# A change to a kernel

A Trainium2 kernel in raw Bass for eight cores. Each change is traced through the code before it is run; then its result is given, and at the end why.

## The inputs

From the reference program:

~~~python
D_MODEL = 1024
BATCH = 8
SEQ = 2048
DEPTH = 4
DEC_BATCH = 128
DEC_SEQ = 4
PAST_LEN = 16384
PAGE_SIZE = 128
N_AB = (DEPTH + 1) // 2
N_C = DEPTH // 2
D_POOL = D_MODEL // 2
POOL_WINDOWS = (2, 4, 8, 16)
N_POOL_GROUPS = len(POOL_WINDOWS)
POOL_GROUP = D_POOL // N_POOL_GROUPS
POOL_HIST = max(POOL_WINDOWS) - 1
D_GMLP = D_MODEL // 2
GMLP_CHUNK = 128
H_GMLP = 4
GMLP_HEAD = D_GMLP // H_GMLP
D_IN_AB = D_POOL + 2 * D_GMLP
D_MIX_AB = D_POOL + D_GMLP
D_CONV = D_MODEL
CONV_WIDTH = 31
CONV_HIST = CONV_WIDTH - 1
D_FF = 4 * D_MODEL
EPS = 1e-6
kernel_name = 'pool_gmlp_conformer_hybrid_step'
def setup_inputs(seed: int = 0) -> dict:
    key = jax.random.key(seed)
    ks = jax.random.split(key, 24)
    f32 = jnp.float32
    def nrm(k, shape, s):
        return s * jax.random.normal(k, shape, f32)
    return {
        'x_prompt': nrm(ks[0], (BATCH, SEQ, D_MODEL), 1.0),
        'x_sample': nrm(ks[1], (DEC_BATCH, DEC_SEQ, D_MODEL), 1.0),
        'state_pool': nrm(ks[2], (N_AB, DEC_BATCH, POOL_HIST, D_POOL), 1.0),
        'state_conv': nrm(ks[3], (N_C, DEC_BATCH, CONV_HIST, D_CONV), 0.5),
        'norm_mix': 1.0 + nrm(ks[4], (DEPTH, D_MODEL), 0.02),
        'norm_ffn': 1.0 + nrm(ks[5], (DEPTH, D_MODEL), 0.02),
        'norm_final': 1.0 + nrm(ks[6], (D_MODEL,), 0.02),
        'ab_w_in': nrm(ks[7], (N_AB, D_MODEL, D_IN_AB), D_MODEL ** -0.5),
        'ab_pool_w': nrm(ks[8], (N_AB, N_POOL_GROUPS, POOL_GROUP, POOL_GROUP), POOL_GROUP ** -0.5),
        'ab_pool_scale': 1.0 + nrm(ks[9], (N_AB, D_POOL), 0.02),
        'ab_ln_g': 1.0 + nrm(ks[10], (N_AB, D_GMLP), 0.02),
        'ab_ln_b': nrm(ks[11], (N_AB, D_GMLP), 0.02),
        'ab_ws': nrm(ks[12], (N_AB, H_GMLP, GMLP_CHUNK, GMLP_CHUNK), GMLP_CHUNK ** -0.5),
        'ab_bs': 1.0 + nrm(ks[13], (N_AB, H_GMLP, GMLP_CHUNK), 0.02),
        'ab_w_out': nrm(ks[14], (N_AB, D_MIX_AB, D_MODEL), D_MIX_AB ** -0.5),
        'c_w_pw1': nrm(ks[15], (N_C, D_MODEL, 2 * D_CONV), D_MODEL ** -0.5),
        'c_w_dw': nrm(ks[16], (N_C, CONV_WIDTH, D_CONV), CONV_WIDTH ** -0.5),
        'c_b_dw': nrm(ks[17], (N_C, D_CONV), 0.02),
        'c_ln_g': 1.0 + nrm(ks[18], (N_C, D_CONV), 0.02),
        'c_ln_b': nrm(ks[19], (N_C, D_CONV), 0.02),
        'c_w_pw2': nrm(ks[20], (N_C, D_CONV, D_MODEL), D_CONV ** -0.5),
        'ffn_w1': nrm(ks[21], (DEPTH, D_MODEL, D_FF), D_MODEL ** -0.5),
        'ffn_w2': nrm(ks[22], (DEPTH, D_FF, D_MODEL), D_FF ** -0.5),
    }
~~~

## The kernel

This version passes the check below. Parts that the changes do not touch are left out, as marked.

~~~python
import numpy as np
import concourse.bass as bass
import concourse.mybir as mybir
from concourse.bass_utils import run_bass_kernel_spmd
F32 = mybir.dt.float32
BF16 = mybir.dt.bfloat16
U8 = mybir.dt.uint8
AF = mybir.ActivationFunctionType
ALU = mybir.AluOpType
NCORES = 8
D = 1024
SEQ = 2048
NS = 64
NSEQ = 16
NTOK = SEQ + NS
# ... lines 16 to 19 left out
NB = 64
# ... lines 21 to 41 left out
    def up(self, key, by=1):
        self.n += by
        self.points[key] = self.n
        return self.sem, by
    def at(self, key):
        return self.sem, self.points.get(key, 0) if self.points.get("counting") else self.points[key]
# ... lines 48 to 51 left out
    def wait_ge(self, sem, val):
        if val > self.seen.get(sem.name, 0):
            self.seen[sem.name] = val
            self.e.wait_ge(sem, val)
# ... lines 56 to 64 left out
        before = self.freed.get(b)
# ... lines 66 to 71 left out
TILES = [Tile(512 * t, 512) for t in range(4)] + [Tile(SEQ, NS)]
def write_program(tables):
# ... lines 74 to 78 left out
    xT = din("xT", [D, NTOK])
    spT = din("spT", [2, 512, NSEQ, 15])
    sp_tm = din("sp_tm", [2, NSEQ, 15, 512])
    scP = din("scP", [2, 128, NB, 4, NSEQ])
    wP_d = din("wP", [2, 128, NB, ND * 8])
# ... lines 84 to 98 left out
    w_pw2_d = din("c_w_pw2", [2, D, D])
    w1_d = din("ffn_w1", [DEPTH, D, 4 * D])
    w2_d = din("ffn_w2", [DEPTH, 4 * D, D])
    yT = dout("yT", [D, NTOK])
    npp = dout("npp", [2, 512, 15])
    nps_old = dout("nps_old", [2, NSEQ, 11, 512])
    nps_new = dout("nps_new", [2, 512, NS])
    ncp = dout("ncp", [2, 128, 8, 32])
    ncs_old = dout("ncs_old", [2, NSEQ, 26, D])
    ncs_new = dout("ncs_new", [2, 128, 8, NS])
    gv = dout("gv", [2, NS, 512])
    PE, ACT, DVE, POOL, SP = (Engine(e) for e in (nc.tensor, nc.scalar, nc.vector, nc.gpsimd, nc.sync))
    def signal(name):
        return Signal(nc, name, tables.setdefault(name, {"counting": True}))
    d_const, d_blk = signal("d_const"), signal("d_blk")
    d_x = [signal("d_x%d" % i) for i in range(6)]
    d_abp, d_ws, d_hist, d_st, d_gv, d_old = (signal(n) for n in ("d_abp", "d_ws", "d_hist", "d_st", "d_gv", "d_old"))
    d_lnbc = signal("d_lnbc")
    d_w = [[signal("d_w%d_%d" % (s, j)) for j in range(2)] for s in range(4)]
    d_hc, d_shs, d_gl, d_pw2, d_sos = (signal(n) for n in ("d_hc", "d_shs", "d_gl", "d_pw2", "d_sos"))
    d_wP = [signal("d_wP%d" % j) for j in range(2)]
    d_sh = [[signal("d_sh%d_%d" % (c, j)) for j in range(2)] for c in range(8)]
    d_ev = [signal("d_ev%d" % j) for j in range(NEV)]
    d_y = signal("d_y")
    ssum = signal("ssum")
    hacc, oacc = signal("hacc"), signal("oacc")
    vacc, aacc, uacc, macc, gacc, pacc, rsum = (signal(n) for n in ("vacc", "aacc", "uacc", "macc", "gacc", "pacc", "rsum"))
    sacc, cacc, conv, lsum, csum = (signal(n) for n in ("sacc", "cacc", "conv", "lsum", "csum"))
    squared, logged, rooted = signal("squared"), signal("logged"), signal("rooted")
    relued, vgelu, acopied, ugelu, vlog, vroot, pmixed = (
        signal(n) for n in ("relued", "vgelu", "acopied", "ugelu", "vlog", "vroot", "pmixed"))
    sigm, stgs, convw, convsq, meansq, silued, clog, croot = (
        signal(n) for n in ("sigm", "stgs", "convw", "convsq", "meansq", "silued", "clog", "croot"))
    warmed = signal("warmed")
    ready, added, normed, hid, xnew = (signal(n) for n in ("ready", "added", "normed", "hid", "xnew"))
    vstat, vnorm, pooledr, gpart, gated = (signal(n) for n in ("vstat", "vnorm", "pooledr", "gpart", "gated"))
    glu, built, cvcopy, cstat, cnorm, csamp = (signal(n) for n in ("glu", "built", "cvcopy", "cstat", "cnorm", "csamp"))
    halo, summed, zeroed = signal("halo"), signal("summed"), signal("zeroed")
    def sb(name, shape, dt=F32):
        return nc.alloc_sbuf_tensor(name, list(shape), dt)
    X = sb("X", [128, 8, NTOK])
    A = sb("A", [128, 8 * NTOK], BF16)
    Av = A[:].rearrange("p (c t) -> p c t", t=NTOK)
# ... lines 142 to 144 left out
    mean_b = sb("mean_b", [128, 128], BF16)
    blk8 = sb("blk8_sb", [128, 16, 8], BF16)
    eps_t, warm = sb("eps_t", [128, 1]), sb("warm", [128, 1])
    n_rt, s_rt = sb("n_rt", [128, 512]), sb("s_rt", [128, NS])
    WORKB = 40960
    work = sb("work", [128, WORKB], U8)
    psum = nc.alloc_psum_tensor("psum", [128, 8, 512], F32)
    banks = Banks()
# ... lines 153 to 183 left out
    pw2 = wview(0, [8, D], BF16)
    gluP = A[:, 0:NB * GC].rearrange("p (b s) -> p b s", s=GC)
    gsP = wview(16384, [NB, ND, NSEQ], BF16)
    gl, hs_s = wview(26624, [8, NS], F32), wview(28672, [8, NS], BF16)
    stg_s = wview(29696, [8, 4, NSEQ], BF16)
    sgs = [wview(30720 + 2048 * j, [512], F32) for j in range(2)]
    csv = wview(26624, [NB, NSEQ], F32)
# ... lines 191 to 196 left out
    Ds, rs_s = wview(20480, [8, NS], F32), wview(24576, [NS], F32)
    cvb_s, sqb_s = wview(22528, [8, NS], BF16), wview(23552, [8, NS], BF16)
# ... lines 199 to 207 left out
    PSS = 3
    def ps_mean(t):
        return 4 + 2 * (t % 2)
    def ps_sq(t):
        return 5 + 2 * (t % 2)
# ... lines 213 to 215 left out
    def late_norm(l):
        return AB_NORMS[l][4][0] if l % 2 == 0 else ("f", l, 1)
# ... lines 218 to 240 left out
    def norm_dst(key):
# ... lines 242 to 244 left out
        return Av[:, :, t.x0:t.x0 + t.n]
# ... lines 246 to 249 left out
    def x_ready(key, half=1):
        kind, l, t = key
        if kind == "f":
            return xnew.at(("p", l, t, 7))
        if kind == "y":
            return xnew.at(last_x(DEPTH, t))
        if l == 0:
            return d_x[half if t == 0 else t + 1].at("x")
        return xnew.at(last_x(l, t))
    def oct_(ap):
        return ap.rearrange("p (s q) -> p q s", q=8)
    def by8(ap):
        return ap.rearrange("p (q s) -> p q s", q=8)
    def smp(ap):
# ... lines 264 to 269 stand in the diff
    def last_x(l, t):
        return ("o", l - 1, 3, t, 7)
    def sp_program():
        xv = xT.rearrange("(c p) t -> p c t", p=128)
        for h in range(2):
            SP.e.dma_start(out=X[:, 4 * h:4 * h + 4, 0:512], in_=xv[:, 4 * h:4 * h + 4, 0:512]).then_inc(*d_x[h].up("x", 16))
        SP.e.dma_start(out=pcols[:], in_=pcols_d).then_inc(*d_const.up("pcols", 16))
# ... lines 277 to 300 left out
        for l in (1, 3):
            SP.wait_ge(*d_gl.at((l, "p")))
        SP.wait_ge(*d_old.at(3))
    def sp_ab_params(l):
        i = l // 2
        if l > 0:
            SP.wait_ge(*csum.at(("p", l - 1, 4, 7)))
        for dst, src in ((Cst, bs_d[i].partition_broadcast(128)), (maskT, maskT_d), (bdmask, bdmask_d),
                         (invcnt, invcnt_d)):
            SP.e.dma_start(out=dst, in_=src).then_inc(*d_abp.up(l, 16))
    def sp_ab(l):
        i = l // 2
        SP.e.dma_start(out=nps_old[i], in_=sp_tm[i, :, 4:15, :]).then_inc(*d_old.up(l, 16))
        SP.wait_ge(*vnorm.at((l, 3, 3)))
        SP.e.dma_start(out=lng_bc, in_=lng_d[i].partition_broadcast(128)).then_inc(*d_lnbc.up(l, 16))
        SP.e.dma_start(out=lnb_bc, in_=lnb_d[i].partition_broadcast(128)).then_inc(*d_lnbc.up(l, 16))
        SP.wait_ge(*acopied.at((l, 3, 3)))
        with nc.allow_non_contiguous_dma(reason="small rows of state and history"):
# ... lines 319 to 327 left out
        SP.e.dma_start(out=nps_new[i].rearrange("(c p) t -> p c t", p=128), in_=a_cmp).then_inc(*d_st.up((l, "s"), 16))
        SP.wait_ge(*vnorm.at((l, 4, "gv")))
        SP.e.dma_start(out=gv[i], in_=vf[:NS, 0, :]).then_inc(*d_gv.up(l, 16))
    def sp_c(l):
        i = l // 2
        SP.e.dma_start(out=ncs_old[i], in_=sc_tm[i, :, 4:30, :]).then_inc(*d_old.up(l, 16))
        SP.wait_ge(*glu.at((l, 4, 7)))
        SP.e.dma_start(out=ncs_new[i], in_=gl).then_inc(*d_gl.up((l, "s"), 16))
        SP.wait_ge(*stgs.at(l))
        SP.wait_ge(*zeroed.at((l, "new")))
        with nc.allow_non_contiguous_dma(reason="16 new columns"):
            for q in range(4):
                for ii in range(8):
                    SP.e.dma_start(out=gsP[q:128:8, ii:NB:8, 4, :],
# ... lines 342 to 350 stand in the diff
                SP.wait_ge(*cacc.at((l, 3, 7)))
            if blk == 32:
                for cc in range(8):
                    SP.wait_ge(*d_sh[cc][0].at((l, NSH - 1)))
# ... lines 355 to 360 stand in the diff
                for ii in range(8):
                    SP.e.dma_start(out=Ds[16 * ii:16 * ii + 16, :, 16 * r:16 * r + 16], in_=csv[r:128:8, ii:NB:8, :]
                                   ).then_inc(*d_sos.up(l, 16))
    def load(page, j, key, dst, src):
        POOL.e.dma_start(out=dst, in_=src).then_inc(*d_w[page][j].up(key, 16))
    def load_w1(l, q):
        p, wv = w1_page(l, q), w1_d[l].rearrange("(kc p) n -> p kc n", p=128)
# ... lines 368 to 373 left out
    def load_va(l, j):
        wv = w_in_d[l // 2].rearrange("(kc p) n -> p kc n", p=128)
        lo = 1024 if j == 0 else 0
        load(VA, j, (l, "va"), rview(VA, 4096 * j, 8, 512), wv[:, :, lo:lo + 512])
    def load_u(l):
        wv = w_in_d[l // 2].rearrange("(kc p) n -> p kc n", p=128)
        load(U, 0, (l, "u"), rview(U, 0, 8, 512), wv[:, :, 512:1024])
        load(U, 1, (l, "u"), rview(U, 4096, 4, 128), pool_w_d[l // 2].rearrange("g c d -> c g d"))
    def load_out(l):
        load(OUT, 0, (l, "out"), rview(OUT, 0, 8, D), w_out_d[l // 2].rearrange("(kc p) n -> p kc n", p=128))
    def load_pw1(l, j):
        load(PW1[j], 0, (l, "pw1"), rview(PW1[j], 0, 8, D),
             w_pw1_d[l // 2].rearrange("(kc p) n -> p kc n", p=128)[:, :, j * D:(j + 1) * D])
    def pool_program():
# ... lines 388 to 394 left out
        POOL.e.dma_start(out=blk8[:], in_=blk8_d.rearrange("p (c r) -> p c r", r=8)).then_inc(*d_blk.up("blk", 16))
        for l in range(DEPTH):
# ... lines 397 to 405 left out
            else:
                POOL.wait_ge(*silued.at((l, 3, 3)))
                load_w1(l, 0)
                POOL.wait_ge(*silued.at((l, 3, 5)))
                load_w2(l, 0)
                POOL.wait_ge(*silued.at((l, 3, 7)))
# ... lines 412 to 436 left out
    def pool_ws(l):
        i = l // 2
        if l > 0:
            POOL.wait_ge(*csum.at(("p", l - 1, 4, 7)))
        POOL.e.dma_start(out=wmT, in_=wsT_d[i].rearrange("h s t -> s h t")).then_inc(*d_ws.up(l, 16))
        POOL.e.dma_start(out=wmTs, in_=wsTs_d[i].rearrange("h s t -> s h t")).then_inc(*d_ws.up(l, 16))
    def pool_ab(l):
        if l > 0:
            POOL.wait_ge(*csum.at(("p", l - 1, 4, 7)))
        POOL.e.memset(a_ext[:, :, 0:15], 0.0).then_inc(*halo.up((l, 0)))
        for T in range(5):
# ... lines 448 to 451 left out
            for g in range(4):
# ... lines 453 to 464 left out
                for step in range(g + 1):
# ... lines 466 to 472 left out
                    POOL.e.tensor_tensor(out=sl(dst, lo, L), in0=sl(cur, lo, L), in1=sl(cur, lo - sh, L - sh), op=ALU.add
# ... lines 474 to 478 left out
    def shuffle_in(eng, j, l, c, i0, i1):
        eng.wait_ge(*glu.at((l, 3, c)))
# ... lines 481 to 484 left out
        POOL.e.dma_start(out=wPs[c % 2], in_=wP_d[l // 2, :, 8 * c:8 * c + 8, :]).then_inc(*d_wP[c % 2].up((l, c), 16))
    def pool_c(l):
# ... lines 487 to 489 left out
        POOL.wait_ge(*d_gv.at(l - 1))
        POOL.e.memset(gsP[:, :, 4, :], 0.0).then_inc(*zeroed.up((l, "new")))
        POOL.e.memset(gluP[:, :, 0:HALO], 0.0).then_inc(*zeroed.up((l, "halo")))
# ... lines 493 to 508 stand in the diff
        pe_norm(("a", 0, 0))
        for l in range(DEPTH):
            (pe_ab if l % 2 == 0 else pe_c)(l)
            pe_ffn(l)
    def pe_take(key, sig, point, b=None):
        b, before = banks.take(key, (sig, point), b)
        if before:
            PE.wait_ge(*before[0].at(before[1]))
        return b
    def pe_norm(key):
        n = TILES[key[2]].n
        b = pe_take(("n",) + key, logged, key)
        PE.wait_ge(*added.at(key))
        PE.e.matmul(psum[:, b, :n], lhsT=ones_b[:], rhs=norm_dst(key)[:, 0, :], start=True, stop=True).then_inc(*ssum.up(key))
    def mm8(out, lhs, rhs):
        for k in range(8):
            ins = PE.e.matmul(out, lhsT=lhs(k), rhs=rhs(k), start=(k == 0), stop=(k == 7), skip_group_check=True)
        return ins
    def pe_project(acc, key, w, ti):
        t = TILES[ti]
        for o in range(8):
            if ti < 4 or o == 0:
                b = pe_take(key + (o if ti < 4 else 7,), xnew, key + (o if ti < 4 else 7,))
            cols = psum[:, b, :] if ti < 4 else smp(psum[:, b, :])[:, o, :]
            ins = mm8(cols, lambda k: w[:, k, o * 128:(o + 1) * 128], lambda k: Av[:, k, t.x0:t.x0 + t.n])
            if ti < 4 or o == 7:
                ins.then_inc(*acc.up(key + (o,)))
    def pe_ffn(l):
        def hidden(q, ti):
            t, p, key = TILES[ti], w1_page(l, q), ffn_norm(l, q, ti)
            w1 = rview(p, 0, 8, 1024)
# ... lines 540 to 545 stand in the diff
                if ti < 4 or j == 0:
                    b = pe_take(("h", l, q, ti, j if ti < 4 else 7), hid, (l, q, ti, j if ti < 4 else 7))
                if j % 4 == 0:
                    PE.wait_ge(*d_w[p][j // 4].at((l, "w1", q)))
                    PE.wait_ge(*normed.at(("f", l, ti, 7)))
                cols = psum[:, b, :] if ti < 4 else smp(psum[:, b, :])[:, j, :]
                ins = mm8(cols, lambda k: w1[:, k, j * 128:(j + 1) * 128], lambda k: Av[:, k, t.x0:t.x0 + t.n])
                if ti < 4 or j == 7:
                    ins.then_inc(*hacc.up((l, q, ti, j)))
        def outer(q, ti, key=None):
# ... lines 556 to 560 left out
            for o in range(8):
                if key and o == 5:
                    pe_norm(key)
                point = ("o", l, q, ti, o if ti < 4 else 7)
                if ti < 4 or o == 0:
                    b = pe_take(point, xnew, point)
                cols = psum[:, b, :] if ti < 4 else smp(psum[:, b, :])[:, o, :]
                ins = mm8(cols, lambda k: w2[:, k, o * 128:(o + 1) * 128], lambda k: hb[:, k, :t.n])
                if ti < 4 or o == 7:
                    ins.then_inc(*oacc.up(point))
# ... lines 571 to 580 left out
        if l == DEPTH - 1:
            pe_norm(("y", l, 3))
            pe_norm(("y", l, 4))
    def pe_ab_gate(l, T):
        PE.wait_ge(*vnorm.at((l, T, 3 if T < 4 else "z")))
        for hd in range(4):
            if T < 4:
                b = pe_take(("g", l, T, hd), gpart, (l, T, hd))
                for k2 in range(4):
                    ins = PE.e.matmul(psum[:, b, 128 * k2:128 * k2 + 128], lhsT=zb[:, k2, hd * 128:(hd + 1) * 128],
                                      rhs=wmT[:, hd, :], start=(k2 == 0), stop=(k2 == 3), skip_group_check=True)
                ins.then_inc(*gacc.up((l, T, hd)))
# ... lines 593 to 595 left out
            ins = PE.e.matmul(smp(psum[:, b, :])[:, hd, :], lhsT=zb[:NS, 0, hd * 128:(hd + 1) * 128], rhs=wmTs[:, hd, :],
                              start=(hd == 0), stop=(hd == 3), skip_group_check=True)
            if hd == 3:
                ins.then_inc(*gacc.up((l, 4, 3)))
    def pe_ab_mix(l, T):
        t, pw = TILES[T], rview(U, 4096, 4, 128)
        PE.wait_ge(*d_w[U][1].at((l, "u")))
        for g in range(4):
# ... lines 604 to 606 left out
            ins = PE.e.matmul(psum[:, b, :] if T < 4 else smp(psum[:, b, :])[:, g, :], lhsT=pw[:, g, :],
                              rhs=Av[:, g, t.x0:t.x0 + t.n], start=True, stop=True, skip_group_check=True)
            ins.then_inc(*macc.up((l, T, g)))
    def pe_ab(l):
        w_v, w_a, w_u = rview(VA, 0, 8, 512), rview(VA, 4096, 8, 512), rview(U, 0, 8, 512)
        def four(acc, name, freed, T, w, mix=False):
            t = TILES[T]
            for c in range(4):
                if mix and c == 2 and T < 4:
                    pe_ab_mix(l, T - 1)
                if T < 4:
                    b = pe_take((name, l, T, c), freed, (l, T, c))
                elif c == 0:
                    b = pe_take((name, l, 4, 3), freed, (l, "cmp") if freed is acopied else (l, 4, 3))
                cols = psum[:, b, :] if T < 4 else smp(psum[:, b, :])[:, c, :]
                ins = mm8(cols, lambda k: w[:, k, c * 128:(c + 1) * 128], lambda k: Av[:, k, t.x0:t.x0 + t.n])
                if T < 4 or c == 3:
                    ins.then_inc(*acc.up((l, T, c)))
            if mix and T == 4:
                pe_ab_mix(l, 3)
        def proj(ti, key=None):
# ... lines 628 to 659 left out
    def pe_c(l):
        w_c, w_s = rview(PW1[0], 0, 8, D), rview(PW1[1], 0, 8, D)
        for ti in MIXT:
            t, h = TILES[ti], norm_dst(("c", l, ti))
            for c in range(8):
                if ti in C_NORM and c == 5:
                    pe_norm(("c", l, C_NORM[ti]))
                if ti < 4:
                    b1 = pe_take(("c", l, ti, c), glu, (l, ti, c) if ti < 3 else (l, "new", c))
                    b2 = pe_take(("s", l, ti, c), sigm, (l, ti, c))
                elif c == 0:
                    b1 = pe_take(("c", l, 4, 7), glu, (l, 4, 7))
                    b2 = pe_take(("s", l, 4, 7), sigm, (l, 4, 7))
# ... lines 673 to 677 left out
                ins = mm8(o2, lambda k: w_s[:, k, c * 128:(c + 1) * 128], lambda k: h[:, k, :])
                if ti < 4 or c == 7:
                    ins.then_inc(*sacc.up((l, ti, c)))
                ins = mm8(o1, lambda k: w_c[:, k, c * 128:(c + 1) * 128], lambda k: h[:, k, :])
                if ti < 4 or c == 7:
                    ins.then_inc(*cacc.up((l, ti, c)))
        def sums(c, pair):
            for t in pair:
                if c == 0:
                    pe_take(("lm", l, t), cnorm, (l, t, 3, "mean"), ps_mean(t))
                    pe_take(("lq", l, t), cstat, (l, t), ps_sq(t))
                PE.wait_ge(*cvcopy.at((l, t, c)))
                PE.e.matmul(psum[:, ps_mean(t), :], lhsT=mean_b[:], rhs=cvb[t % 2], start=(c == 0), stop=(c == 7),
                            skip_group_check=True)
                PE.wait_ge(*convsq.at((l, t, c)))
                PE.e.matmul(psum[:, ps_sq(t), :], lhsT=mean_b[:], rhs=sqb[t % 2], start=(c == 0), stop=(c == 7),
                            skip_group_check=True).then_inc(*lsum.up((l, t, c)))
        PE.wait_ge(*zeroed.at((l, "halo")))
        PE.wait_ge(*d_hc.at(l))
        PE.wait_ge(*d_shs.at(l))
        for blk in range(NB):
            c = blk // 8
            if blk % 8 == 0:
                PE.wait_ge(*d_sh[c][0].at((l, NSH - 1)))
# ... lines 702 to 719 stand in the diff
        def group(t, o, b=None):
            b = pe_take(("p", l, t, o), xnew, ("p", l, t, o), b)
# ... lines 722 to 738 stand in the diff
                PE.wait_ge(*convsq.at((l, "s")))
                for x, src in ((0, cvb_s), (1, sqb_s)):
                    for c in range(8):
# ... lines 742 to 755 stand in the diff
        act_squares(("a", 0, 0), 1)
        act_root(("a", 0, 0))
        for l in range(DEPTH):
            (act_ab if l % 2 == 0 else act_c)(l)
            act_ffn(l)
    def act_squares(key, half):
        t = TILES[key[2]]
        lo, hi = (4 * half, 4 * half + 4) if t.n == 512 else (0, 8)
        if half and t.n < 512:
            return
        ACT.wait_ge(*x_ready(key, half))
# ... lines 767 to 770 left out
    def act_log(key):
# ... lines 772 to 775 left out
        ACT.e.activation(out=norm_rt(key)[:, :n], in_=psum[:, banks.of[("n",) + key], :n], func=AF.Ln, scale=1.0 / D,
# ... lines 777 to 783 left out
    def act_ffn(l):
        evictions = [(q, ti, j) for q in range(4) for ti in range(5) for j in (range(8) if ti < 4 else [7])]
        for n, (q, ti, j) in enumerate(evictions):
# ... lines 787 to 789 left out
                ACT.wait_ge(*gated.at((l, 3, 3)))
            if n >= 2:
                ACT.wait_ge(*hid.at((l,) + evictions[n - 2]))
            ACT.e.activation(out=rbs[n % 2], in_=psum[:, banks.of["h", l, q, ti, j], :], func=AF.Relu
# ... lines 794 to 800 stand in the diff
                    act_squares(key, 0)
                if j == 1 or ti == 4:
                    act_squares(key, 1)
                if j == 7:
# ... lines 805 to 811 left out
    def act_ab_mix(l, T):
        t = TILES[T]
        for g in range(4):
            ACT.wait_ge(*macc.at((l, T, g)))
            ps = psum[:, banks.of["m", l, T, g], :] if T < 4 else smp(psum[:, banks.of["m", l, 4, 3], :])[:, g, :]
            ACT.e.activation(out=Av[:, g, t.x0:t.x0 + t.n], in_=ps, func=AF.Identity, scale=pc(PC_PSCALE + l // 2 * 4 + g)
                             ).then_inc(*pmixed.up((l, T, g)))
    def act_ab(l):
        ACT.wait_ge(*d_const.at("pcols"))
        def gelu_u(T):
            for c in range(4) if T < 4 else [3]:
# ... lines 823 to 827 left out
                if T < 4:
                    out, ps = u[:, c, :], psum[:, banks.of["u", l, T, c], :]
                else:
                    out, ps = u_s, smp(psum[:, banks.of["u", l, 4, 3], :])[:, 0:4, :]
                ACT.e.activation(out=out, in_=ps, func=AF.Gelu).then_inc(*ugelu.up((l, T, c)))
        for T in range(5):
# ... lines 834 to 839 left out
            for k2 in range(ns):
# ... lines 841 to 843 left out
                ACT.e.activation(out=vf[:m, k2, :], in_=psum[:m, banks.of["v", l, T, k2], :], func=AF.Gelu
# ... lines 845 to 879 left out
    def act_c(l):
        i = l // 2
        n = 0
        for ti in MIXT:
            for c in range(8) if ti < 4 else [7]:
                if ti in C_NORM:
                    key = "c", l, C_NORM[ti]
                    if c == 0:
                        if ti in (1, 2):
                            ACT.wait_ge(*cacc.at((l, ti - 1, 7)))
# ... lines 890 to 892 left out
                if n >= 2:
                    ACT.wait_ge(*glu.at(gates[n - 2]))
                ps, sg = psum[:, banks.of["s", l, ti, c], :], sgs[n % 2]
                ACT.e.activation(out=by8(sg) if ti < 4 else sg, in_=oct_(ps) if ti < 4 else ps, func=AF.Sigmoid
                                 ).then_inc(*sigm.up((l, ti, c)))
                gates = (gates if n else []) + [(l, ti, c) if ti < 3 or ti == 4 else (l, "new", c)]
# ... lines 899 to 901 left out
            if ti == 4:
                ACT.wait_ge(*glu.at((l, 4, 7)))
                ACT.e.activation(out=stg_s, in_=gl.rearrange("p c (s q) -> p c q s", q=4), func=AF.Copy
                                 ).then_inc(*stgs.up(l))
        def squares(c, pair):
            for t in pair:
                if c or t >= 2:
                    ACT.wait_ge(*lsum.at((l, t, c - 1) if c else (l, t - 2, 7)))
                ACT.e.activation(out=by8(sqb[t % 2]), in_=cv(c, t), func=AF.Square).then_inc(*convsq.up((l, t, c)))
        for blk in range(NB):
            ACT.wait_ge(*conv.at((l, blk | 1)))
            if blk >= NEV:
                ACT.wait_ge(*d_ev[blk % NEV].at((l, blk - NEV)))
            else:
# ... lines 916 to 926 stand in the diff
                ACT.wait_ge(*cnorm.at((l, t - 2, 3)))
            ACT.e.activation(out=rs[t % 2], in_=psum[:, ps_mean(t), :], func=AF.Square).then_inc(*meansq.up((l, t)))
        def roots(tiles):
            for t in tiles:
                ACT.wait_ge(*cstat.at((l, t)))
                ACT.e.activation(out=rs[t % 2], in_=rs[t % 2], func=AF.Ln, bias=eps_t[:, 0:1]).then_inc(*clog.up((l, t)))
            for t in tiles:
                ACT.wait_ge(*clog.at((l, t)))
                ACT.e.activation(out=rs[t % 2], in_=rs[t % 2], func=AF.Exp, scale=-0.5).then_inc(*croot.up((l, t)))
        def silu(t, c):
            ACT.wait_ge(*cnorm.at((l, t, c // 2)))
            ACT.e.activation(out=by8(Av[:, c, 512 * t:512 * t + 512]), in_=cv(c, t), func=AF.Silu,
                             scale=pc(PC_CLG + 8 * i + c), bias=pc(PC_CLB + 8 * i + c)).then_inc(*silued.up((l, t, c)))
        def preload(func, key):
            if len(key) > 1:
                ACT.wait_ge(*warmed.at(key[1]))
# ... lines 943 to 957 stand in the diff
        for c in range(8):
            silu(2, c)
        ACT.wait_ge(*d_sos.at(l))
        ACT.e.activation(out=sqb_s, in_=Ds, func=AF.Square).then_inc(*convsq.up((l, "s")))
        act_squares(("f", l, 0), 0)
        act_squares(("f", l, 0), 1)
        for c in range(8):
            silu(3, c)
        ACT.wait_ge(*lsum.at((l, "s")))
        b = banks.of["ls", l]
        ACT.e.activation(out=rs_s, in_=psum[:, b, 0:NS], func=AF.Square).then_inc(*meansq.up((l, "s")))
        ACT.wait_ge(*cstat.at((l, "s", "var")))
        ACT.e.activation(out=rs_s, in_=rs_s, func=AF.Ln, bias=eps_t[:, 0:1]).then_inc(*clog.up((l, "s")))
        act_log(("f", l, 0))
        ACT.wait_ge(*clog.at((l, "s")))
        ACT.e.activation(out=rs_s, in_=rs_s, func=AF.Exp, scale=-0.5).then_inc(*croot.up((l, "s")))
# ... lines 974 to 980 stand in the diff
    def dve_program():
        DVE.e.memset(ones_b[:], 1.0).then_inc(*ready.up("ones"))
        DVE.e.memset(mean_b[:], 1.0 / D).then_inc(*ready.up("mean"))
        DVE.e.memset(eps_t[:], EPS).then_inc(*ready.up("eps"))
        dve_add_chunks(("a", 0, 0))
        DVE.wait_ge(*d_const.at("pcols"))
        for c in range(8):
            dve_apply(("a", 0, 0), c)
# ... lines 989 to 995 left out
        DVE.e.tensor_tensor(out=wmT, in0=wmT, in1=maskT.unsqueeze(1).to_broadcast([128, 4, 128]), op=ALU.mult
                            ).then_inc(*ready.up(("wmT", l)))
        DVE.e.tensor_tensor(out=wmTs, in0=wmTs, in1=bdmask.unsqueeze(1).to_broadcast([64, 4, 64]), op=ALU.mult
                            ).then_inc(*ready.up(("ws", l)))
    def dve_add_chunks(key):
        sq = norm_dst(key)
        DVE.wait_ge(*squared.at(key + (8,)))
        for w in (4, 2, 1):
            if w < 4:
                DVE.wait_ge(*added.at(key + (2 * w,)))
            DVE.e.tensor_tensor(out=sq[:, 0:w, :], in0=sq[:, 0:w, :], in1=sq[:, w:2 * w, :], op=ALU.add
                                ).then_inc(*added.up(key + (w,) if w > 1 else key))
    def dve_apply(key, c):
        t = TILES[key[2]]
        out, x, r = norm_dst(key)[:, c, :], X[:, c, t.x0:t.x0 + t.n], norm_rt(key)
        if key[0] == "y":
            out = x
        DVE.wait_ge(*rooted.at(key))
        DVE.e.scalar_tensor_tensor(out=out, in0=x, scalar=pc(norm_gain(key) + c), in1=r, op0=ALU.mult, op1=ALU.mult
                                   ).then_inc(*normed.up(key + (c,)))
    def dve_add(sig, key, ti):
        t, o = TILES[ti], key[-1]
        DVE.wait_ge(*sig.at(key))
        ps = psum[:, banks.of[key], :]
# ... lines 1020 to 1023 left out
        if sig is csum:
# ... lines 1025 to 1027 left out
        DVE.e.tensor_tensor(out=x, in0=ps, in1=x, op=ALU.add).then_inc(*xnew.up(key))
    def dve_ffn(l):
        def outer(q, ti, key=None):
            if q == 0:
                DVE.wait_ge(*xnew.at(("p", l, ti, 7)))
            else:
                DVE.wait_ge(*xnew.at(("o", l, q - 1, ti, 7)))
            for o in range(8) if ti < 4 else [7]:
                if key:
                    dve_apply(key, o)
                dve_add(oacc, ("o", l, q, ti, o), ti)
        n = 0
        for q in range(4):
            for ti in range(5):
                t, key = TILES[ti], ffn_norm(l, q, ti)
                hb = hids[(5 * q + ti) % 2]
                for j in range(8) if ti < 4 else [7]:
                    DVE.wait_ge(*relued.at((l, q, ti, j)))
                    if q or ti > 1:
                        m = 5 * q + ti - 2
                        DVE.wait_ge(*oacc.at(("o", l, m // 5, m % 5, 7)))
                    DVE.e.tensor_tensor(out=hb[:, j, :] if ti < 4 else hb[:, :, :NS],
                                        in0=psum[:, banks.of["h", l, q, ti, j], :] if ti < 4 else smp(psum[:, banks.of["h", l, q, ti, j], :]),
# ... lines 1051 to 1057 stand in the diff
                        dve_add_chunks(key)
                if key and ti == 4:
                    dve_add_chunks(key)
                if q == 0 and ti == 0 and l % 2 == 0:
# ... lines 1062 to 1064 left out
                if key and ti == 4:
                    for c in range(8):
                        dve_apply(key, c)
# ... lines 1068 to 1070 left out
        if l == DEPTH - 1:
            for t in (3, 4):
                dve_add_chunks(("y", l, t))
            for t in (3, 4):
                for c in range(8):
                    dve_apply(("y", l, t), c)
    def dve_ab_gate(l, T):
        i, t = l // 2, TILES[T]
        for hd in range(4):
            DVE.wait_ge(*gacc.at((l, T, hd if T < 4 else 3)))
            DVE.wait_ge(*ready.at(("cst", l)))
            if T < 4:
                ps, cst, out = psum[:, banks.of["g", l, T, hd], :].rearrange("p (k t) -> p k t", t=128), Cst[:, hd, :], tmp
                cst, out = cst.unsqueeze(1).to_broadcast([128, 4, 128]), tmp.rearrange("p (k t) -> p k t", t=128)
                to, uu = tmp, u[:, hd, :]
            else:
                ps = smp(psum[:, banks.of["g", l, 4, 3], :])[:, hd, :].rearrange("p (s j) -> p s j", j=4)
# ... lines 1088 to 1093 left out
            DVE.e.scalar_tensor_tensor(out=out, in0=ps, scalar=pc(PC_GLG + 4 * i + hd), in1=cst, op0=ALU.mult, op1=ALU.add
# ... lines 1095 to 1098 left out
            DVE.e.tensor_tensor(out=Av[:, 4 + hd, t.x0:t.x0 + t.n], in0=to, in1=uu, op=ALU.mult
# ... lines 1100 to 1123 left out
    def dve_ab(l):
        i = l // 2
        for T in range(5):
# ... lines 1127 to 1145 left out
            if T == 4:
# ... lines 1147 to 1150 left out
                DVE.e.scalar_tensor_tensor(out=vf[:m, 0, :], in0=vf[:m, 0, :], scalar=vr[:m, 0:1], in1=lnb_bc[:m, :],
                                           op0=ALU.mult, op1=ALU.add).then_inc(*vnorm.up((l, 4, "gv")))
                dve_add_chunks(keys[0])
            if T and l:
                DVE.wait_ge(*xnew.at(last_x(l, T - 1)))
# ... lines 1156 to 1162 left out
            if T == 0:
                DVE.wait_ge(*rsum.at(l))
                DVE.wait_ge(*d_abp.at(l))
                for hd in range(4):
                    DVE.e.scalar_tensor_tensor(out=Cst[:, hd, :], in0=psum[:, banks.of["rs", l], 128 * hd:128 * hd + 128],
                                               scalar=pc(PC_GLB + 4 * i + hd), in1=Cst[:, hd, :], op0=ALU.mult, op1=ALU.add
# ... lines 1169 to 1171 left out
    def dve_c(l):
# ... lines 1173 to 1175 left out
        for ti in MIXT:
            for c in range(8) if ti < 4 else [7]:
                key = ("c", l, C_NORM[ti]) if ti in C_NORM else None
                if key and c == 3:
                    dve_add_chunks(key)
                if key and c >= 6:
                    for k in range(4 * c - 24, 4 * c - 20):
                        dve_apply(key, k)
                DVE.wait_ge(*sigm.at((l, ti, c)))
                DVE.wait_ge(*cacc.at((l, ti, c)))
                ps, sg = psum[:, banks.of["c", l, ti, c], :], sgs[n % 2]
                n += 1
                if ti == 4:
                    DVE.e.tensor_tensor(out=gl, in0=smp(ps), in1=smp(sg), op=ALU.mult).then_inc(*glu.up((l, 4, c)))
                    continue
                DVE.e.tensor_tensor(out=stage[:, c, :, 64 * ti:64 * ti + 64], in0=oct_(ps), in1=by8(sg), op=ALU.mult
                                    ).then_inc(*glu.up((l, ti, c)))
                if ti == 3:
                    if c == 0:
                        DVE.wait_ge(*d_gl.at((l, "s")))
                        DVE.wait_ge(*stgs.at(l))
                    DVE.e.tensor_tensor(out=by8(gl[:, c, 0:32]), in0=oct_(ps)[:, :, 60:64], in1=by8(sg)[:, :, 60:64],
                                        op=ALU.mult).then_inc(*glu.up((l, "new", c)))
# ... lines 1199 to 1207 left out
        def copies(c, pair):
            for t in pair:
                if c or t >= 2:
                    DVE.wait_ge(*lsum.at((l, t, c - 1) if c else (l, t - 2, 7)))
# ... lines 1212 to 1221 stand in the diff
        DVE.wait_ge(*d_blk.at("blk"))
# ... lines 1223 to 1237 stand in the diff
            DVE.e.tensor_tensor(out=rs[t % 2], in0=psum[:, ps_sq(t), :], in1=rs[t % 2], op=ALU.subtract
                                ).then_inc(*cstat.up((l, t)))
        def two(g, t):
            return Dv[:, 2 * g:2 * g + 2, :, 64 * t:64 * t + 64]
        def minus_mean(t, g):
            DVE.e.tensor_tensor(out=two(g, t), in0=two(g, t),
                                in1=by8(psum[:, ps_mean(t), :]).unsqueeze(1).to_broadcast([128, 2, 8, 64]), op=ALU.subtract
                                ).then_inc(*cnorm.up((l, t, g, "mean")))
        def times_root(t, g):
            DVE.wait_ge(*croot.at((l, t)))
            DVE.wait_ge(*cnorm.at((l, t, g, "mean")))
            DVE.e.tensor_tensor(out=two(g, t), in0=two(g, t),
                                in1=by8(rs[t % 2]).unsqueeze(1).to_broadcast([128, 2, 8, 64]), op=ALU.mult
                                ).then_inc(*cnorm.up((l, t, g)))
# ... lines 1252 to 1290 stand in the diff
        DVE.wait_ge(*lsum.at((l, "s")))
        DVE.e.tensor_tensor(out=rs_s, in0=psum[:, b, NS:2 * NS], in1=rs_s, op=ALU.subtract
                            ).then_inc(*cstat.up((l, "s", "var")))
        DVE.e.tensor_tensor(out=Ds, in0=Ds, in1=psum[:, b, 0:NS].unsqueeze(1).to_broadcast([128, 8, NS]), op=ALU.subtract
                            ).then_inc(*cstat.up((l, "s", "sub")))
        DVE.wait_ge(*croot.at((l, "s")))
# ... lines 1297 to 1306 stand in the diff
    dve_program()
    pool_program()
    sp_program()
# ... lines 1310 to 1331 left out
def kernel(x_prompt, x_sample, state_pool, state_conv, norm_mix, norm_ffn, norm_final,
# ... lines 1333 to 1337 left out
    bdw = np.repeat(f(c_b_dw).reshape(2, NB, 16).transpose(2, 0, 1).reshape(16, 2 * NB), 8, axis=0)
# ... lines 1339 to 1342 left out
    wP = np.zeros((2, 16, 8, NB, ND, 8), np.float32)
    for q in range(8):
        for d in range(ND):
            for r in range(8):
                k = 30 - 8 * d - r + q
                if 0 <= k < CW:
                    wP[:, :, q, :, d, r] = w[:, k].reshape(2, NB, 16).transpose(0, 2, 1)
# ... lines 1350 to 1379 left out
    R = res.results
# ... lines 1381 to 1383 left out
    ncp = np.stack([R[c]["ncp"].reshape(2, 128, 8, 8, 4).transpose(0, 4, 3, 2, 1).reshape(2, 32, D)[:, 2:]
# ... lines 1385 to 1400 left out
~~~

## The check

Each version is built for the chip and then run in the instruction-level simulator with its race detector on. The run must end, and the outputs must be finite and agree with the reference within bounds. A version can fail by a data race, a semaphore race, a deadlock, NaN or inf, wrong values, a read of memory that it has not written, or a refusal by the build. The simulator fills memory that was never written with NaN and refuses most reads of bytes that still belong to an earlier tile.

## Change 1, to the kernel above

~~~diff
--- before.py
+++ after.py
@@ -264,6 +264,8 @@
         return ap.rearrange("p (c t) -> p c t", t=NS)
     def cv(c, t):
         return Dv[:, c, :, 64 * t:64 * t + 64]
+    def pw2_part(k):
+        return (0, 0, 0, 0, 1, 1, 2, 2)[k]
     def conv_landed(eng, l, blk):
         for j in range(NEV):
             eng.wait_ge(*d_ev[j].at((l, max(b for b in range(blk + 1) if b % NEV == j))))
@@ -342,9 +344,6 @@
                                    in_=stg_s[16 * ii:16 * ii + 16, :, q, :]).then_inc(*d_shs.up(l, 16))
         for c in range(8):
             shuffle_in(SP, 0, l, c, 0, NSH)
-        SP.wait_ge(*glu.at((l, "new", 7)))
-        with nc.allow_non_contiguous_dma(reason="small state rows"):
-            SP.e.dma_start(out=ncp[i], in_=gl[:, :, 0:32]).then_inc(*d_gl.up((l, "p"), 16))
         for blk in range(NB):
             c, ii = blk // 8, blk % 8
             if blk == 0:
@@ -355,6 +354,9 @@
                     SP.wait_ge(*d_sh[cc][1].at((l, 7)))
             SP.wait_ge(*convw.at((l, blk)))
             SP.e.dma_start(out=Dv[16 * ii:16 * ii + 16, c, :, :], in_=evs[blk % NEV]).then_inc(*d_ev[blk % NEV].up((l, blk), 16))
+        SP.wait_ge(*glu.at((l, "new", 7)))
+        with nc.allow_non_contiguous_dma(reason="small state rows"):
+            SP.e.dma_start(out=ncp[i], in_=gl[:, :, 0:32]).then_inc(*d_gl.up((l, "p"), 16))
         SP.wait_ge(*csamp.at((l, "in", 1)))
         with nc.allow_non_contiguous_dma(reason="16 columns of the sample"):
             for r in range(4):
@@ -493,16 +495,18 @@
         POOL.e.dma_start(out=gsP[:, :, 0:4, :], in_=scP[i]).then_inc(*d_hc.up(l, 16))
         load_wP(l, 0)
         load_wP(l, 1)
+        pw2_v = w_pw2_d[i].rearrange("(kc p) n -> p kc n", p=128)
+        POOL.wait_ge(*cacc.at((l, 2, 7)))
+        POOL.e.dma_start(out=pw2[:, 0:4, :], in_=pw2_v[:, 0:4, :]).then_inc(*d_pw2.up((l, 0), 16))
         for c in range(8):
             shuffle_in(POOL, 1, l, c, NSH, 8)
-        POOL.wait_ge(*cacc.at((l, 3, 7)))
-        pw2_v = w_pw2_d[i].rearrange("(kc p) n -> p kc n", p=128)
-        POOL.e.dma_start(out=pw2[:, 0:6, :], in_=pw2_v[:, 0:6, :]).then_inc(*d_pw2.up((l, 0), 16))
         for c in range(2, 8):
             POOL.wait_ge(*built.at((l, 8 * c - 9)))
             load_wP(l, c)
+        conv_landed(POOL, l, NB - 9)
+        POOL.e.dma_start(out=pw2[:, 4:6, :], in_=pw2_v[:, 4:6, :]).then_inc(*d_pw2.up((l, 1), 16))
         conv_landed(POOL, l, NB - 1)
-        POOL.e.dma_start(out=pw2[:, 6:8, :], in_=pw2_v[:, 6:8, :]).then_inc(*d_pw2.up((l, 1), 16))
+        POOL.e.dma_start(out=pw2[:, 6:8, :], in_=pw2_v[:, 6:8, :]).then_inc(*d_pw2.up((l, 2), 16))
     def pe_program():
         PE.wait_ge(*ready.at("ones"))
         PE.wait_ge(*ready.at("mean"))
@@ -540,6 +544,8 @@
             for j in range(8):
                 if key and ti < 4 and j == 7:
                     pe_norm(key)
+                if l % 2 and q == 0 and ti == 0 and j == 1:
+                    pe_norm(late_norm(l))
                 if l % 2 == 0 and q == 0 and ti == 0 and j == 4:
                     pe_ab_gate(l, 4)
                     pe_ab_mix(l, 4)
@@ -702,18 +708,18 @@
                 PE.wait_ge(*d_sh[c][1].at((l, 7)))
             if blk % 2 == 0:
                 b = pe_take(("cv", l, blk // 2), convw, (l, blk + 1), blk // 2 % 3)
-            if blk % 32 == 0:
-                pe_take(("cs", l, blk // 32), csamp, (l, "in", blk // 32), PSS)
             PE.wait_ge(*built.at((l, blk)))
             dg = dgs[blk % 3]
             for d in range(ND):
                 PE.e.matmul(psum[:, b, 256 * (blk % 2):256 * (blk % 2) + 256], lhsT=dg[:, d, :],
                             rhs=gluP[:, blk, HALO - d:GC - d], start=(d == 0), stop=(d == ND - 1), skip_group_check=True)
+            if blk % 32 == 0:
+                pe_take(("cs", l, blk // 32), csamp, (l, "in", blk // 32), PSS)
             for d in range(ND):
                 ins = PE.e.matmul(psum[:, PSS, 16 * (blk % 32):16 * (blk % 32) + 16], lhsT=dg[:, d, :],
                                   rhs=gsP[:, blk, 4 - d, :], start=(d == 0), stop=(d == ND - 1), skip_group_check=True)
             ins.then_inc(*conv.up((l, blk)))
-            if blk % 8 == 1 and c > 1:
+            if blk % 8 == 5 and c > 1:
                 sums(c - 2, (0, 1))
         sums(6, (0, 1))
         sums(7, (0, 1))
@@ -722,17 +728,33 @@
             for k in range(8):
                 if o == 0:
                     PE.wait_ge(*silued.at((l, t, k)))
-                    PE.wait_ge(*d_pw2.at((l, k // 6)))
                 ins = PE.e.matmul(psum[:, b, :], lhsT=pw2[:, k, o * 128:(o + 1) * 128],
                                   rhs=Av[:, k, 512 * t:512 * t + 512], start=(k == 0), stop=(k == 7), skip_group_check=True)
             ins.then_inc(*csum.up(("p", l, t, o)))
-        for o in range(8):
+        def four(t, bs):
+            for o in range(4):
+                pe_take(("p", l, t, o), xnew, ("p", l, t, o), bs[o])
+            for k in range(8):
+                PE.wait_ge(*silued.at((l, t, k)))
+                if t == 0:
+                    PE.wait_ge(*d_pw2.at((l, pw2_part(k))))
+                for o in range(4):
+                    ins = PE.e.matmul(psum[:, bs[o], :], lhsT=pw2[:, k, o * 128:(o + 1) * 128],
+                                      rhs=Av[:, k, 512 * t:512 * t + 512], start=(k == 0), stop=(k == 7), skip_group_check=True)
+                    if k == 7:
+                        ins.then_inc(*csum.up(("p", l, t, o)))
+        four(0, (0, 1, 2, ps_sq(0)))
+        for o in range(4, 8):
             group(0, o, o % 4)
-            sums(o, (2, 3))
+            if o > 4:
+                sums(o - 5, (2, 3))
         for o in range(8):
             group(1, o, o % 4)
-        banks.n = 0
-        for o in range(8):
+            if o < 5:
+                sums(o + 3, (2, 3))
+        four(2, (0, 1, 2, 3))
+        banks.n = 4
+        for o in range(4, 8):
             if o == 4:
                 b = pe_take(("ls", l), cstat, (l, "s", "sub"))
                 PE.wait_ge(*cvcopy.at((l, "s")))
@@ -742,14 +764,14 @@
                         ins = PE.e.matmul(psum[:, b, NS * x:NS * x + NS], lhsT=mean_b[:], rhs=src[:, c, :], start=(c == 0),
                                           stop=(c == 7), skip_group_check=True)
                 ins.then_inc(*lsum.up((l, "s")))
-            if o == 7:
+            group(2, o, o)
+        four(3, (0, 1, 2, 3))
+        for o in range(4, 8):
+            if o == 4:
                 pe_norm(("f", l, 0))
-            group(2, o)
-        for o in range(8):
             group(3, o)
         PE.wait_ge(*silued.at((l, 4, 7)))
         pe_project(csum, ("p", l, 4), pw2, 4)
-        pe_norm(("f", l, 1))
     def act_program():
         ACT.wait_ge(*ready.at("eps"))
         act_squares(("a", 0, 0), 0)
@@ -794,7 +816,7 @@
                              ).then_inc(*relued.up((l, q, ti, j)))
             if q == 0 and ti == 0 and j == 5 and l % 2 == 0:
                 act_ab_mix(l, 4)
-            if q == 0 and ti == 0 and j == 0:
+            if q == 0 and ti == 0 and j == l % 2:
                 act_root(late_norm(l))
             if key:
                 if j == 0 or ti == 4:
@@ -916,11 +938,12 @@
                 ACT.wait_ge(*glu.at((l, "new", 7)))
             ACT.e.activation(out=evs[blk % NEV], in_=psum[:, banks.of["cv", l, blk // 2], 256 * (blk % 2):256 * (blk % 2) + 256],
                              func=AF.Identity, bias=pc(PC_BDW + i * NB + blk)).then_inc(*convw.up((l, blk)))
-            if blk % 8 == 7 and blk > 8:
-                conv_landed(ACT, l, blk // 8 * 8 - 1)
-                squares(blk // 8 - 1, (0, 1))
-        conv_landed(ACT, l, NB - 1)
-        squares(7, (0, 1))
+            if blk % 8 == 1 and blk > 16:
+                conv_landed(ACT, l, blk // 8 * 8 - 9)
+                squares(blk // 8 - 2, (0, 1))
+        for c in (6, 7):
+            conv_landed(ACT, l, 8 * c + 7)
+            squares(c, (0, 1))
         def mean_square(t):
             ACT.wait_ge(*lsum.at((l, t, 7)))
             if t >= 2:
@@ -943,15 +966,17 @@
             ACT.e.activation(out=warm[:], in_=eps_t[:], func=func).then_inc(*warmed.up(key[0]))
         preload(AF.Ln, [(l, "ln")] + ([(l - 2, "silu")] if l > 1 else []))
         mean_square(0)
-        roots((0,))
         mean_square(1)
-        roots((1,))
+        roots((0, 1))
         preload(AF.Silu, [(l, "silu"), (l, "ln")])
         for c in range(8):
             silu(0, c)
         for c in range(8):
+            if c < 6 and c % 2 == 0:
+                squares(c // 2, (2, 3))
+            silu(1, c)
+        for c in range(3, 8):
             squares(c, (2, 3))
-            silu(1, c)
         mean_square(2)
         mean_square(3)
         roots((2, 3))
@@ -974,7 +999,7 @@
         act_exp(("f", l, 0))
         for c in range(8):
             ACT.wait_ge(*cnorm.at((l, "s")))
-            ACT.e.activation(out=Av[:, c, SEQ:NTOK], in_=Ds[:, c, :], func=AF.Silu,
+            ACT.e.activation(out=Av[:, c, SEQ:NTOK], in_=Ds[:, (c + 4) % 8, :], func=AF.Silu,
                              scale=pc(PC_CLG + 8 * i + c), bias=pc(PC_CLB + 8 * i + c)).then_inc(*silued.up((l, 4, c)))
         act_squares(("f", l, 1), 0)
         act_squares(("f", l, 1), 1)
@@ -1051,7 +1076,8 @@
                                         in1=rbs[n % 2] if ti < 4 else smp(rbs[n % 2]), op=ALU.mult).then_inc(*hid.up((l, q, ti, j)))
                     n += 1
                     if q == 0 and ti == 0:
-                        dve_apply(late_norm(l), j)
+                        for c in [j] if l % 2 == 0 else [[], [], [0], [1, 2], [3], [4, 5], [6], [7]][j]:
+                            dve_apply(late_norm(l), c)
                         if j == 5 and l % 2 == 0:
                             dve_ab_gate(l, 4)
                     if key and j == 4:
@@ -1212,10 +1238,11 @@
                 DVE.e.tensor_copy(by8(cvb[t % 2]), cv(c, t)).then_inc(*cvcopy.up((l, t, c)))
         def sample_in(half):
             DVE.wait_ge(*conv.at((l, 32 * half + 31)))
-            DVE.wait_ge(*d_gl.at((l, "p")))
+            if half:
+                DVE.wait_ge(*d_gl.at((l, "p")))
             DVE.wait_ge(*d_shs.at(l))
             b = pcols[:, PC_BDW + i * NB + 32 * half:PC_BDW + i * NB + 32 * half + 32]
-            DVE.e.tensor_tensor(out=csv[:, 32 * half:32 * half + 32, :],
+            DVE.e.tensor_tensor(out=csv[:, 32 - 32 * half:64 - 32 * half, :],
                                 in0=psum[:, PSS, :].rearrange("p (b s) -> p b s", s=NSEQ),
                                 in1=b.unsqueeze(2).to_broadcast([128, 32, NSEQ]), op=ALU.add
                                 ).then_inc(*csamp.up((l, "in", half)))
@@ -1223,15 +1250,16 @@
         build(0)
         build(1)
         for blk in range(NB):
+            if blk == 32:
+                sample_in(0)
             if blk + 2 < NB:
                 build(blk + 2)
-            if blk == 32:
-                sample_in(0)
-            if blk % 8 == 7 and blk > 8:
-                conv_landed(DVE, l, blk // 8 * 8 - 1)
-                copies(blk // 8 - 1, (0, 1))
-        conv_landed(DVE, l, NB - 1)
-        copies(7, (0, 1))
+            if blk % 8 == 1 and blk > 16:
+                conv_landed(DVE, l, blk // 8 * 8 - 9)
+                copies(blk // 8 - 2, (0, 1))
+        for c in (6, 7):
+            conv_landed(DVE, l, 8 * c + 7)
+            copies(c, (0, 1))
         def variance(t):
             DVE.wait_ge(*meansq.at((l, t)))
             DVE.wait_ge(*lsum.at((l, t, 7)))
@@ -1252,39 +1280,43 @@
         def add(t, o):
             dve_add(csum, ("p", l, t, o), t)
         variance(0)
-        minus_mean(0, 0)
-        minus_mean(0, 1)
-        times_root(0, 0)
-        minus_mean(0, 2)
-        times_root(0, 1)
-        minus_mean(0, 3)
-        times_root(0, 2)
-        times_root(0, 3)
         variance(1)
+        for g in range(4):
+            minus_mean(0, g)
+        for g in range(4):
+            times_root(0, g)
+        for g in range(4):
+            minus_mean(1, g)
+            if g % 2:
+                add(0, g - 1)
+                add(0, g)
         sample_in(1)
         for g in range(4):
-            minus_mean(1, g)
-        for g in range(4):
             times_root(1, g)
-        for o in range(8):
-            copies(o, (2, 3))
-            add(0, o)
+            if g < 3:
+                copies(g, (2, 3))
+            add(0, g + 4)
+        for o in range(5):
+            copies(o + 3, (2, 3))
+            add(1, o)
         variance(2)
         variance(3)
         for g in range(4):
             minus_mean(2, g)
-            add(1, g)
+            if g < 3:
+                add(1, g + 5)
         for g in range(4):
             times_root(2, g)
-            add(1, g + 4)
         DVE.wait_ge(*d_sos.at(l))
         DVE.e.tensor_copy(cvb_s, Ds).then_inc(*cvcopy.up((l, "s")))
         for g in range(4):
             minus_mean(3, g)
+        for o in range(4):
+            add(2, o)
         for g in range(4):
             times_root(3, g)
         dve_add_chunks(("f", l, 0))
-        for o in range(8):
+        for o in range(4, 8):
             add(2, o)
         b = banks.of["ls", l]
         DVE.wait_ge(*meansq.at((l, "s")))
@@ -1297,10 +1329,11 @@
         DVE.wait_ge(*cstat.at((l, "s", "sub")))
         DVE.e.tensor_tensor(out=Ds, in0=Ds, in1=rs_s.unsqueeze(1).to_broadcast([128, 8, NS]), op=ALU.mult
                             ).then_inc(*cnorm.up((l, "s")))
-        dve_add_chunks(("f", l, 1))
         for o in range(8):
             dve_apply(("f", l, 0), o)
+        for o in range(8):
             add(3, o)
+        dve_add_chunks(("f", l, 1))
         add(4, 7)
     pe_program()
     act_program()
~~~

### Trace

1. Hunks in order.
 - `pw2_part` maps k to `d_pw2` parts 0, 1, 2.
 - SP sends `ncp` (reads `gl`, increments `d_gl` "p") after the block loop.
 - POOL loads `pw2` in three parts: 0:4 after `cacc (l,2,7)`, 4:6 after `conv_landed(NB-9)`, 6:8 after `conv_landed(NB-1)`.
 - PE: the late norm moves into `hidden` at j 1; the `cs` take moves behind the prompt matmuls; `sums` shift; `four` is new; banks change in tiles 0, 2 and 3, `banks.n = 4`.
 - ACT: `act_root` at `j == l % 2`; `squares` delayed; `roots((0, 1))` joined; `Ds` indexed by `(c + 4) % 8`.
 - DVE: late applies respread; `sample_in` swaps the halves of `csv` and waits `d_gl` only in half 1; copies, adds, means and roots are reordered.

2. Sample halves. `csv` covers bytes 26624..30719. Half 0 now writes rows 32:64, bytes 28672..30719, over `hs_s` and `stg_s`. The `stg_s` readers are SP DMAs counted by `d_shs`, still waited. The writer of `hs_s` is not printed; if PE reads it as the sample's norm tile, that read lies before `conv (l,31)` on PE. Half 1 writes 26624..28671, over `gl`, after `d_gl` "p". Positions: block 0 goes to row 32, so with `ii:NB:8` chunk 0 reaches `Ds[:, 4]`; ACT reads `(0 + 4) % 8 = 4`, and chunk 7 reads 3. The sums over `cvb_s` and `sqb_s` run over all eight chunks, so order is immaterial there. Values agree.

3. Could the later `ncp` stall SP? The block loop needs `convw`, `conv` and `built`. `sample_in(0)` at block 32 waits `conv (l,31)`, whose `built (l,31)` came at DVE trip 29, and no longer waits `d_gl` "p". `sample_in(1)` follows the block loops, so `ncp` goes out first. PE's take for ("cs", l, 1) waits `csamp (l,"in",0)`, issued by DVE before `build(34)`. No cycle is found.

4. `pw2` parts. `[8, D]` in bf16 takes 2048 bytes per k, so 0:4 is bytes 0..8191, 4:6 is 8192..12287 and 6:8 is 12288..16383. The last two now load later than, or with the same wait as, before. The first is earlier: after `cacc (l,2,7)` instead of `(l,3,7)`. What else lives in 0..8191 is in left-out lines, the norm tiles' placement (`norm_dst`) included, so this point stays open. `pw2_part` gives 0 for k 0..3, 1 for 4..5 and 2 for 6..7, and `four(0, ...)` waits all three before any other group reads `pw2`.

5. Late norm. PE takes it before hidden j 1 and waits `added ("f", l, 1)`, which DVE issues before `add(4,7)`, ahead of any hidden tile. ACT roots it after relu 1, and DVE applies begin at j 2: the lists `[0] [1,2] [3] [4,5] [6] [7]` cover all eight once. Nothing waits backwards.

6. Front of the output stage, by hand. `ps_mean(0)` is 4, `ps_sq(0)` 5, and for t = 1 they are 6 and 7. `four(0, (0, 1, 2, 5))`: bank 5 waits `cstat (l,0)` from `variance(0)`. `group(0, 4..7)` uses banks 0, 1, 2, 3; bank 3 waits `csamp (l,"in",1)`, which DVE issues after `add(0,0..3)`, whose csum points come from `four(0)`. `sums(0, (2,3))`, issued after `group(0,5)`, takes bank 4 (`cnorm (l,0,3,"mean")`), 5 (`xnew ("p",l,0,3)`), 6 and 7; all precede.

7. Middle trip. DVE at g = 2 runs `copies(2)` and needs `lsum (l,2,1)`; PE gives it after `group(0,6)`, with `convsq` from ACT's `squares(1)` behind `silu(1,1)`, which needs only `cnorm (l,1,0)`. `group(1, 4)` then `sums(7)` match DVE's `copies(7)` and `add(1,4)`. `four(2, (0, 1, 2, 3))` waits `xnew` of (1,4)..(1,7), which DVE adds in its loop and under `minus_mean(2, g)`. This runs.

8. Tail of tile 2: which bank does ("ls", l) get? PE executes `banks.n = 4`, then at o = 4 `b = pe_take(("ls", l), cstat, (l, "s", "sub"))` with no bank named, and next `group(2, o, o)`, which names bank o. The body choosing a bank when none is named is left out, but `banks.n` is the rotation counter that the code resets, so the plain reading gives 4. That bank's earlier user, ("lm", l, 2), is released by `cnorm (l,2,3,"mean")`, which DVE has issued.

9. The next take is `pe_take(("p", l, 2, 4), xnew, ..., 4)` on the same bank. `before` is then the pair left by "ls", and `PE.wait_ge(*before[0].at(before[1]))` waits for `cstat (l,"s","sub")`. If the counter stepped before use, "ls" would sit in bank 5, and `group(2, 5, 5)` would make the same wait one trip later.

10. Who issues `cstat (l,"s","sub")`? DVE does, in the subtraction of `psum[:, b, 0:NS]` from `Ds`. Its order there is `dve_add_chunks(("f", l, 0))`, then `for o in range(4, 8): add(2, o)`, then the waits on `meansq` and `lsum`, the variance, and the subtraction. `add(2, 4)` runs `dve_add`, whose first instruction waits `csum ("p",l,2,4)`. PE increments that only at the end of `group(2, 4)`, behind the wait of step 9. Thus DVE waits on PE and PE on DVE. Each engine has its own in-order stream and meets the others only through semaphores, as the Trainium skill's architecture overview states, so neither can step past.

11. Could an older count satisfy PE's wait? The sample "sub" point follows every `cstat` (l, 0..3) and the sample variance in DVE order, so its value exceeds everything reached earlier in that layer. Before the change the groups rotated too: "ls" took one bank, groups 4 to 6 the next ones, and the norm and group 7 came after that. No group of tile 2 reused the "ls" bank, so the cycle is new.

12. The rest: `four(3, (0, 1, 2, 3))` follows `add(2, 0..3)`, which DVE places before `times_root(3, g)`; sound, but PE never reaches it in layer 1.

13. Weighing. The open early `pw2` load would at most be a race on unseen bytes. The bank named twice in tile 2 of layer 1 gives a circular wait between PE and DVE on every schedule. The forecast is a deadlock there, with the unprinted body of `take` as the remaining doubt.

Verdict before the run: it deadlocks (chance of passing: 8 in 100).

### Result

The version failed with a semaphore race.

~~~text
SemaphoreRace: PE (I-5498) waits for semaphore $126 d_pw2 >= 32, which can be met by Pool (I-25574) (incremented it to 32) and also by Pool (I-25582) (incremented it to 48): on hardware the wait may pass after either.
~~~

## Trying a fix

PE's wait `d_pw2 >= 32` stands for `(l, 1)` in layer 1: parts 0, 1 and 2 bring 16, 32 and 48. The change added the third part. Pool issues parts 1 and 2 with only `conv_landed(POOL, l, NB - 1)` between them, and that covers `d_ev`, not part 1. Part 2's increment is ordered after neither PE's wait nor part 1's increment, so early increments of part 2 can fill the count while `pw2[:, 4:6, :]` is incomplete. A repair must put part 1's completion before part 2's issue; one Pool wait does so without another semaphore. Trace steps 8 to 10 also likely hold: "ls" and `group(2, 4, 4)` share bank 4. Naming bank 0 for "ls" breaks that cycle, because `add(2, 0)` precedes `add(2, 4)`.

~~~diff
--- before.py
+++ after.py
@@ -507,4 +507,5 @@
         POOL.e.dma_start(out=pw2[:, 4:6, :], in_=pw2_v[:, 4:6, :]).then_inc(*d_pw2.up((l, 1), 16))
         conv_landed(POOL, l, NB - 1)
+        POOL.wait_ge(*d_pw2.at((l, 1)))
         POOL.e.dma_start(out=pw2[:, 6:8, :], in_=pw2_v[:, 6:8, :]).then_inc(*d_pw2.up((l, 2), 16))
     def pe_program():
@@ -757,5 +758,5 @@
         for o in range(4, 8):
             if o == 4:
-                b = pe_take(("ls", l), cstat, (l, "s", "sub"))
+                b = pe_take(("ls", l), cstat, (l, "s", "sub"), 0)
                 PE.wait_ge(*cvcopy.at((l, "s")))
                 PE.wait_ge(*convsq.at((l, "s")))
~~~

Part 2 now follows the full count of 32, so only parts 0 and 1 can meet PE's wait. Part 1 depends on nothing that Pool does later, so the new wait closes no cycle. With "ls" in bank 0, `group(2, 4..7)` no longer waits for the sample subtraction; `four(3, ...)` does, and DVE reaches it after `add(2, 7)`. The unprinted `take` and the shifted rotation afterwards remain the main risk. Chance of passing: 80 in 100.

The patched version passed the check.

The pass confirms that Pool's wait for part 1 cures the race; the patched version was not run on a chip. Its price is the overlap of parts 1 and 2 in flight. The try's "must" is too strong: a semaphore of its own for part 2, or an issue of part 2 that is ordered after PE's wait for part 1, would also remove the race. The bank hunk was never run alone, so neither the cycle nor the need for bank 0 is proven. That "ls" otherwise gets bank 4 is a guess at the left-out body of `take`.

## Why change 1 failed

The rule comes from the Trainium skill's DMA page: the engines of one DMA finish independently, so with two DMAs in flight on one semaphore an intermediate count does not tell which of them has landed. The count is tied to the earlier DMA when the later increment is ordered after the earlier one's full count, or after the wait itself. Before the change `load_wP` transfers, likely awaited, stood between the two parts. A chip can be harmed: PE may read `pw2[:, 4:6, :]` too early. The intervening time makes that unlikely but does not order it.

The trace in hindsight. Step 4 went wrong. It checked the bytes and the map, then closed on "`four(0, ...)` waits all three before any other group reads `pw2`". That sentence is true, because 48 needs all three in full, but the step also assumed that each lower threshold identifies its own DMA. Asking which wait separates the second landing from the third issue shows none. Step 13 then ranked only a race on unseen bytes.

Steps 8 to 11 describe a second fault that the printed order supports, if `take` gives "ls" one of the banks 4 to 7. The failing run stopped at a wait that lies earlier, in `four(0, ...)`, so it tested nothing of this. The patched version moved "ls" to bank 0 together with the cure, so its pass does not settle it either. The deadlock remains likely, but step 13 was wrong to forecast it as the failure that the run would report.

To carry over. When a change splits a load into more DMAs on one semaphore, write the running count beside each and look for the order that proves one landed before the next is issued, or that the next is issued only after the consumer's wait has passed. Where an intermediate threshold is waited on and both are missing, part of its count can come from the later DMA.
